# A change to a kernel

A Trainium2 kernel in Tile. Each change is traced through the code before it is run; then its result is given, and at the end why.

## The inputs

From the reference program:

~~~python
D_MODEL = 1024
BATCH = 1
SEQ = 1024
DEPTH = 1
MIX_WIDTH = D_MODEL
ATTN_WIDTH = MIX_WIDTH // 2
ATTN_HEADS = 8
ATTN_HEAD_DIM = ATTN_WIDTH // ATTN_HEADS
DILATED_PATTERNS = ((128, 1), (512, 4), (2048, 16))
ATTN_BLOCK = 128
ATTN_PAD_UNIT = ATTN_BLOCK * 16
HGRN_WIDTH = MIX_WIDTH - ATTN_WIDTH
HGRN_EXPAND = 128
HGRN_HEADS = HGRN_WIDTH // HGRN_EXPAND
HGRN_FDIM = HGRN_EXPAND
HGRN_IDIM = HGRN_WIDTH // HGRN_HEADS
HGRN_CHUNK = 64
D_FF = 2816
CONV_WIDTH = 3
NORM_EPS = 1e-6
IN_SIZES = (ATTN_WIDTH, ATTN_WIDTH, ATTN_WIDTH, HGRN_WIDTH, HGRN_WIDTH, HGRN_WIDTH, HGRN_WIDTH)
IN_TOTAL = sum(IN_SIZES)
IN_SPLITS = [sum(IN_SIZES[:j + 1]) for j in range(len(IN_SIZES) - 1)]
kernel_name = 'hybrid_dilated_attn_hgrn2_convglu'
_drawn_inputs = setup_inputs
def setup_inputs(seed: int = 0) -> dict:
    key = jax.random.key(seed)
    ks = jax.random.split(key, 13)
    f32 = jnp.float32
    nrm = lambda k, shape: jax.random.normal(k, shape, f32)
    return {
        'x': nrm(ks[0], (BATCH, SEQ, D_MODEL)),
        'norm1_g': 1.0 + 0.02 * nrm(ks[1], (DEPTH, D_MODEL)),
        'w_in': nrm(ks[2], (DEPTH, D_MODEL, IN_TOTAL)) * D_MODEL ** -0.5,
        'attn_norm_g': 1.0 + 0.02 * nrm(ks[3], (DEPTH, ATTN_WIDTH)),
        'hgrn_norm_g': 1.0 + 0.02 * nrm(ks[4], (DEPTH, HGRN_WIDTH)),
        'hgrn_lb_logits': 0.1 * nrm(ks[5], (DEPTH + 1, HGRN_WIDTH)),
        'w_out': nrm(ks[6], (DEPTH, MIX_WIDTH, D_MODEL)) * MIX_WIDTH ** -0.5,
        'norm2_g': 1.0 + 0.02 * nrm(ks[7], (DEPTH, D_MODEL)),
        'w_up': nrm(ks[8], (DEPTH, D_MODEL, 2 * D_FF)) * D_MODEL ** -0.5,
        'conv_w': nrm(ks[9], (DEPTH, CONV_WIDTH, D_FF)) * CONV_WIDTH ** -0.5,
        'conv_b': 0.02 * nrm(ks[10], (DEPTH, D_FF)),
        'w_down': nrm(ks[11], (DEPTH, D_FF, D_MODEL)) * D_FF ** -0.5,
        'final_norm_g': 1.0 + 0.02 * nrm(ks[12], (D_MODEL,)),
    }
def setup_inputs(seed=0):
    import zlib
    import numpy as np
    out = dict(_drawn_inputs(seed))
    spreads = {}
    factors = {'attn_norm_g': 4.947,
     'hgrn_norm_g': 8.0,
     'hgrn_lb_logits': 8.0,
     'norm2_g': 4.371,
     'conv_b': 6.374,
     'final_norm_g': 2.895}
    for name, (base, spread) in spreads.items():
        noise = np.random.default_rng([zlib.crc32(name.encode()), seed]).standard_normal(out[name].shape)
        drawn = base * np.exp(spread * noise) if base else spread * noise
        out[name] = __import__('jax').numpy.asarray(drawn.astype(out[name].dtype))
    for name, factor in factors.items():
        out[name] = (out[name] * factor).astype(out[name].dtype)
    return out
~~~

## The kernel

This version passes the check below. Parts that the changes do not touch are left out, as marked.

~~~python
import math
from contextlib import ExitStack
from itertools import islice
import concourse.bass as bass
import concourse.tile as tile
from concourse import mybir
from concourse._compat import with_exitstack
from concourse.masks import make_identity
F32 = mybir.dt.float32
F32R = mybir.dt.float32r
I32 = mybir.dt.int32
AF = mybir.ActivationFunctionType
ALU = mybir.AluOpType
PSUM = bass.MemoryType.PSUM
P = 128
SEQ = 1024
DM = 1024
NCT = DM // P
H2 = 512
NH = 8
DH = 64
NG = 4
NFF = 22
EPS = 1e-6
KS = 4
NPAIR = 10
BIG = 1e30
V_G1 = 0
V_AG = 8
V_HG = 12
V_LB = 16
V_G2 = 24
V_CW = 32
V_CB = V_CW + 3 * NFF
V_GF = V_CB + NFF
V_N = V_GF + 8
def f32(ap):
    return ap.bitcast(F32)
class Ring:
    def __init__(self, nc, pool, plan, tag="w", raws=5, depth=5, low=None):
        self.nc, self.pool, self.tag = nc, pool, tag
        self.RAWS, self.DEPTH, self.low = raws, depth, low or nc.gpsimd
        self.plan, self.at, self.live, self.n = list(plan), 0, {}, 0
        self.raws = 0
        self.aside = {}
        self.on_vector = ()
        self.order = self.pin = lambda ins: ins
        self.high = nc.scalar.copy
    def raw(self, src=None):
        t = self.pool.tile([P, H2], F32, tag=f"raw{self.tag}", name=f"raw{self.tag}{self.raws}", bufs=self.RAWS)
        self.raws += 1
        if src is not None:
            t = t[:, : src.shape[-1]]
            self.order(self.nc.sync.dma_start(t, src))
        return t
    def fill(self, count=99):
        while count and self.at < len(self.plan):
            key, src = self.plan[self.at]
            other = key in self.aside
            if (other and self.aside[key] is None) or (not other and self.n == self.DEPTH):
                return
            count -= 1
# ... lines 63 to 68 left out
            else:
                self.n += 1
                hi = self.pool.tile([P, H2], F32R, tag=f"{self.tag}hi", name=f"{self.tag}hi{i}", bufs=self.DEPTH)
                lo = self.pool.tile([P, H2], F32R, tag=f"{self.tag}lo", name=f"{self.tag}lo{i}", bufs=self.DEPTH)
            self.pin(self.high(hi[:, :w], raw))
            low = self.nc.vector if key in self.on_vector or key[0] in self.on_vector else self.low
            self.pin(low.tensor_sub(lo[:, :w], raw, f32(hi[:, :w])))
            self.live[key] = (hi, lo)
    def get(self, key):
        return self.live[key]
    def done(self, key):
        del self.live[key]
        self.n -= key not in self.aside
        self.fill()
class Mix:
    def __init__(self, nc, w):
        self.nc, self.w, self.g1 = nc, w, None
    def part(self, i):
        return self.w[:, H2 * i : H2 * (i + 1)]
    def a11(self, ring):
        self.g0, self.v0, self.v1 = (ring.raw(self.part(i)) for i in range(3))
        return self.g0
    def s1(self, ring):
        self.s = ring.raw()
        self.nc.vector.tensor_add(self.s, self.v0, self.v1)
        self.nc.vector.tensor_sub(self.v0, self.g0, self.v0)
        return self.s
    def s2(self, ring):
        self.nc.vector.tensor_sub(self.s, self.s, self.g0)
        return self.s
    def s3(self, ring):
        return self.v0
    def a12(self, ring):
        if self.g1 is None:
            self.g1 = ring.raw(self.part(3))
        return self.g1
    def s4(self, ring):
        self.nc.vector.tensor_sub(self.s, self.a12(ring), self.s)
        return self.s
    def a22(self, ring):
        return self.v1
class DownMix:
    def __init__(self, nc, pool, w, k, s, t, r, order):
        self.nc, self.pool, self.w, self.k, self.order = nc, pool, w, k, order
        self.s, self.t, self.r = s, t, r
    def load(self, f, i, t):
        self.order(self.nc.sync.dma_start(t, self.w[2 * self.k + f, :, i * H2 : (i + 1) * H2]))
        return t
    def a22(self, ring):
        self.s = self.load(1, 1, self.s)
        return self.s
    def s1(self, ring):
        self.load(0, 1, self.t)
        self.nc.vector.tensor_add(self.s, self.t, self.s)
        return self.s
    def a11(self, ring):
        self.load(0, 0, self.r)
        return self.r
    def s3(self, ring):
        self.nc.vector.tensor_sub(self.t, self.r, self.t)
        return self.t
    def s2(self, ring):
        self.nc.vector.tensor_sub(self.s, self.s, self.r)
        return self.s
    def a12(self, ring):
        self.load(1, 0, self.r)
        return self.r
    def s4(self, ring):
        self.nc.vector.tensor_sub(self.s, self.r, self.s)
        return self.s
class Fill:
    def __init__(self):
        self.q, self.credit = [], 0.0
    def add(self, *gens):
        self.q += gens
    def run(self, us=1e9):
        self.credit += us
        while self.q and self.credit > 0:
            c = next(self.q[0], None)
            if c is None:
                self.q.pop(0)
            else:
                self.credit -= c
        if us > 1e6:
            self.credit = 0.0
@with_exitstack
def hybrid_kernel(ctx: ExitStack, tc: tile.TileContext, xT, w_qk, w_tok, w_hg, w_out, w_up,
                  w_down, vecs, amask, hmask, out):
    nc = tc.nc
    PE, DVE, ACT, POOL = nc.tensor, nc.vector, nc.scalar, nc.gpsimd
    ctx.enter_context(tc.manual_schedule(engines={mybir.EngineType.PE}))
    def pool(name, side, **kw):
        return tc.tile_pool(name=name, bufs=1, side=side, reuse_waits="tile", **kw)
    cpool = ctx.enter_context(pool("const", "left"))
    ringp = ctx.enter_context(pool("ring", "left"))
    vec = cpool.tile([P, V_N], F32, name="vec")
    nc.scalar.dma_start(vec, vecs)
    ACT.preload_act_table_set("natural_log_exp_and_others")
    ones_r = cpool.tile([P, P], F32R, name="ones")
    ones = f32(ones_r)
    lb = cpool.tile([P, 96], F32, name="lb")
    epool = ctx.enter_context(pool("eps", "right"))
    eps_ = epool.tile([P, 120], F32, name="eps")
# ... lines 172 to 174 left out
    ident = rv.tile([P, P], F32, name="ident")
    R1T = rv.tile([P, P], F32, name="R1T")
# ... lines 177 to 182 left out
    def want(key, src):
        plan.append(((key, 0), src[:, 0:H2]))
        plan.append(((key, 1), src[:, H2 : 2 * H2]))
    def want_tok(key, g):
        for i in range(4):
            plan.append(((key, i), w_tok[g, i // 2, :, (i % 2) * H2 : (i % 2 + 1) * H2]))
    def want_iv(i):
        def piece(c):
            def load(ring):
                t = ring.raw()
                w = w_tok[2:4, c // 4, :, (c % 4) * 256 : (c % 4 + 1) * 256]
                ring.order(nc.sync.dma_start(t.rearrange("p (g n) -> p g n", g=2), w.rearrange("g p n -> p g n")))
                return t
            return load
        for c in range(NCT):
            plan.append(((("iv", i), c), piece(c)))
    def want_hg(kind, h):
        want((kind, h), w_hg[4 * {"hq": 0, "hf": 1, "hg": 2}[kind] + h])
    for i in range(2):
        for h in range(2):
            plan.append(((("qk", h), i), w_qk[h, :, i * H2 : (i + 1) * H2]))
    want_tok("V0", 0)
    for h in (2, 3):
# ... lines 206 to 216 left out
    HG = [(x, h, hf, hf == 1) for h in range(2) for x in ("hf", "hq", "hg") for hf in range(2)]
# ... lines 218 to 225 left out
    def out_order(hf, d):
        order = [(p, e) for p in range(2) for e in (d, d + 1)]
        return sorted(order, key=lambda x: x[1]) if (hf, d) == (0, 0) else order
    for hf in range(2):
        for d in range(0, NCT, 2):
            for part, e in out_order(hf, d):
                plan.append(((("out", hf, e), part), w_out[e, :, part * H2 : (part + 1) * H2]))
    def part(f, i):
        return w_up[f, :, H2 * i : H2 * (i + 1)]
# ... lines 235 to 241 left out
    ring = Ring(nc, ringp, plan)
    ring.on_vector = [("qk", 0), ("qk", 1), "V0"]
    def col(j):
        return vec[:, j : j + 1]
    def rstd(y, t, ss, inv):
        ACT.activation(t, ss, AF.Ln, bias=epst, scale=inv)
        ACT.activation(y, t, AF.Exp, scale=-0.5)
        ACT.activation(t, y, AF.Square)
        DVE.scalar_tensor_tensor(t, ss, EPS / inv, t, op0=ALU.add, op1=ALU.mult)
        ACT.activation(t, t, AF.Identity, bias=onehalf, scale=-0.5 * inv)
        DVE.tensor_mul(y, t, y)
        return y
    def rstd_part(y, t, ss, inv):
        ACT.activation(t, ss, AF.Ln, bias=epst, scale=inv)
        ACT.activation(y, t, AF.Exp, scale=-0.5)
        ACT.activation(t, y, AF.Square)
        DVE.scalar_tensor_tensor(t, ss, EPS / inv, t, op0=ALU.add, op1=ALU.mult)
        DVE.scalar_tensor_tensor(y, t, -3.0 / inv, y, op0=ALU.add, op1=ALU.mult)
        return y
    def parts_of(x, tile):
        hi, lo = tile("hi"), tile("lo")
        ACT.copy(hi, x)
        DVE.tensor_sub(lo, x, f32(hi))
        return hi, lo
    def sum_parts(ps, parts):
        for i, x in enumerate(parts):
            PE.matmul(ps, ones_r, x, start=(i == 0), stop=(i == len(parts) - 1))
    def rtile(name, dt=F32):
        return rv.tile([P, H2], dt, tag="r", name=name, bufs=8)
    def vtile(shape, dt, name):
        return rv.tile(shape, dt, tag="v", name=name, bufs=2)
    u_cm = pool("u", "left")
    up_ = u_cm.__enter__()
    uhi = up_.tile([P, NCT, SEQ], F32R, name="uhi")
    ulo = up_.tile([P, NCT, SEQ], F32R, name="ulo")
    R1 = up_.tile([P, SEQ], F32, name="R1")
    ps1_cm = pool("ps1", "left", space=PSUM)
    ps1 = ps1_cm.__enter__()
    def bank(tag, name):
        return ps1.tile([P, H2], F32, tag=tag, name=name, bufs=2)
    at_cm = pool("at", "right")
    at = at_cm.__enter__()
    drv_cm = tc.tile_pool(name="drv", bufs=1, space=bass.MemoryType.DRAM)
    drv = drv_cm.__enter__()
    def aside(i):
        t = at.tile([P, 2, H2], F32R, tag="k0", name=f"tw{i}", bufs=2)
        return t[:, 0], t[:, 1]
    ring.aside = {(("qk", 1), i): aside for i in range(2)}
    ring.aside["a12", 1] = None
    warm = bank("mm", "warm")
    def busy(n):
        for _ in range(n):
            PE.matmul(warm[:, :P], ones, ones, start=True, stop=True)
# ... lines 295 to 298 left out
    def load_x(hf, c):
        pin(nc.sync.dma_start(xts[hf][:, c], xT[c, :, halves[hf]]))
    sums = {}
    def scale_x(hf, c):
        t = halves[hf]
        x = xts[hf][:, c]
        pin(ACT.mul(uhi[:, c, t], x, col(V_G1 + c)))
        pin(DVE.scalar_tensor_tensor(ulo[:, c, t], x, col(V_G1 + c), f32(uhi[:, c, t]), op0=ALU.mult, op1=ALU.subtract))
    squares = {}
    def square_x(hf, c, order=lambda ins: ins):
        sq = squares[hf, c] = rtile(f"sq{hf}_{c}")
        order(ACT.activation(sq, xts[hf][:, c], AF.Square))
    def sum_x(hf, c, order=lambda ins: ins):
        if c == 1:
            sums[hf] = squares[hf, 0]
        order(DVE.tensor_add(sums[hf], sums[hf], squares[hf, c]))
    def rms1(hf):
        ss = bank("t", f"ss{hf}")
        PE.matmul(ss, ones, sums[hf], start=True, stop=True)
        st = bank("t", f"sst{hf}")
        for i in range(4):
            PE.matmul(st[:, i : i + 1], sums[hf][:, i * P : (i + 1) * P], ones[:, 0:1], start=True, stop=True)
        rstd(R1[:, halves[hf]], rtile(f"rt{hf}"), ss, 1.0 / DM)
        tm = rv.tile([P, 64], F32, name=f"rst{hf}")
        rstd(R1T[:, 4 * hf : 4 * hf + 4], tm[:, 0:4], st[:, 0:4], 1.0 / DM)
    ring.order = ring.pin = pin
    load_x(0, 0)
    ring.high = DVE.tensor_copy
    ring.fill(1)
    ring.high = ACT.copy
# ... lines 329 to 348 left out
    ring.order = ring.pin = lambda ins: ins
    def dense(key, hf, evac, last, tag="mm"):
        t = halves[hf]
        ps = bank(tag, f"p{key}{hf}".translate({ord(x): "_" for x in "(', )"}))
        for c in range(NCT):
            hi, lo = ring.get((key, c // 4))
# ... lines 355 to 360 left out
            busy(b[1])
            if last and c % 4 == 3:
                ring.done((key, c // 4))
            yield 0.65
        evac(ps)
    def tok(key, t, evac, last, tag="mm"):
        ps = bank(tag, f"p{key}_{t}")
        tk = slice(t * P, (t + 1) * P)
        for c in range(NCT):
            hi, lo = ring.get((key, c // 2))
            s = slice((c % 2) * 256, (c % 2 + 1) * 256)
            PE.matmul(ps[:, :256], uhi[:, c, tk], hi[:, s], start=(c == 0), stop=False)
            PE.matmul(ps[:, :256], uhi[:, c, tk], lo[:, s], start=False, stop=False)
            PE.matmul(ps[:, :256], ulo[:, c, tk], hi[:, s], start=False, stop=(c == NCT - 1))
            if last and c % 2 == 1:
                ring.done((key, c // 2))
            yield 0.33
        evac(t, ps)
    def two(kind, i, evac):
        key = f"{kind}_{i}"
        for e in range(2):
            o = bank("mm", f"p{key}_{e}")[:, :256]
            tk = slice((2 * i + e) * P, (2 * i + e + 1) * P)
            for c in range(NCT):
                hi, lo = ring.get((key, c // 2))
                s = slice((c % 2) * 256, (c % 2 + 1) * 256)
                PE.matmul(o, uhi[:, c, tk], hi[:, s], start=(c == 0), stop=False)
                PE.matmul(o, uhi[:, c, tk], lo[:, s], start=False, stop=False)
                PE.matmul(o, ulo[:, c, tk], hi[:, s], start=False, stop=(c == NCT - 1))
                if e and c % 2 == 1:
                    ring.done((key, c // 2))
                yield 0.33
            evac(2 * i + e, o)
    def tok_pair(i, evac, lag=2):
        ps = {}
        for k in range(NCT + lag):
            for e in range(2):
                c = k - e * lag
                if not 0 <= c < NCT:
                    continue
                if c == 0:
                    ps[e] = bank("mm", f"piv{i}_{e}")
                hi, lo = ring.get((("iv", i), c))
                tk = slice((2 * i + e) * P, (2 * i + e + 1) * P)
                PE.matmul(ps[e], uhi[:, c, tk], hi, start=(c == 0), stop=False)
                PE.matmul(ps[e], uhi[:, c, tk], lo, start=False, stop=False)
                PE.matmul(ps[e], ulo[:, c, tk], hi, start=False, stop=(c == NCT - 1))
                if e:
                    ring.done((("iv", i), c))
                yield 0.65
                if c == NCT - 1:
                    evac(2 * i + e, ps[e])
    fill = Fill()
    raw = {}
    iv = None
    if True:
        FAR, NEAR = 192, 256
        def by_residue(ap):
            return ap.rearrange("p (b l r) -> p b r l", l=32, r=4)
        def in_order(ap):
            return ap.rearrange("p (b r l) -> p b r l", l=32, r=4)
        nat = at.tile([P, SEQ], F32, tag="k0", name="nat", bufs=2)
        sel = at.tile([P, FAR + NEAR], F32, tag="P0", name="sel", bufs=2)
        mask = at.tile([P, FAR + NEAR], F32, name="mask")
        scratch = drv.tile([P, FAR + NEAR], F32, name="scratch")
        nat1 = at.tile([P, FAR + NEAR], F32, tag="P1", name="nat1", bufs=2)
        nc.sync.dma_start(nat1[:, 0:NEAR], amask[:, SEQ - NEAR :])
        nc.sync.dma_start(nat[0:32, 0:768], amask[0:P:4, 0:768])
        POOL.tensor_scalar(in_order(sel[:, FAR:]), by_residue(nat1[:, 0:NEAR]), DH ** 0.5, 0.0, op0=ALU.mult, op1=ALU.add)
        POOL.tensor_scalar(sel[0:32, 0:FAR], nat[0:32, 0:768:4], DH ** 0.5, 0.0, op0=ALU.mult, op1=ALU.add)
        nc.sync.dma_start(scratch[:, FAR:], sel[:, FAR:])
        nc.sync.dma_start(scratch[0:32, 0:FAR], sel[0:32, 0:FAR])
        for r in range(4):
            nc.sync.dma_start(mask[32 * r : 32 * r + 32, FAR:], scratch[r:P:4, FAR:])
            nc.sync.dma_start(mask[32 * r : 32 * r + 32, 0:FAR], scratch[0:32, 0:FAR])
        tri = [at.tile([P, 2, 2, P], F32, name=f"tri{i}") for i in range(2)]
        for t in tri:
            POOL.memset(t, 0.0)
        for v, n, inv in ((V_AG, 4, 1.0 / 512), (V_HG, 4, 1.0 / P), (V_G2, 8, 1.0 / DM), (V_GF, 8, 1.0 / DM)):
            pin(POOL.tensor_scalar(vec[:, v : v + n], vec[:, v : v + n], -0.5 * inv, 0.0, op0=ALU.mult, op1=ALU.add))
        qk = {}
        def qk_half(h, hf, last, tag="mm"):
            t = halves[hf]
            p, r0 = h // 2, 64 * (h % 2)
            def evac(ps):
                if p not in qk:
                    qk[p] = [at.tile([P, SEQ], F32, tag=x, name=f"{x}{p}", bufs=2) for x in ("qp", "kp")]
                qp, kp = qk[p]
                for dst, y in ((qp, slice(0, 64)), (kp, slice(64, 128))):
                    DVE.tensor_mul(in_order(dst[r0 : r0 + 64, t]), by_residue(ps[y]), by_residue(R1[y, t]))
            return dense(("qk", h), hf, evac, last, tag)
        def qk_block(h):
            return [qk_half(h, 0, False), qk_half(h, 1, True)]
        V = None
        vd = drv.tile([SEQ, NH * DH], F32, name="vd")
        def v_evac(g):
            def evac(t, ps):
                nonlocal V
                if V is None:
                    V = vtile([P, 8, NH, DH], F32, "V")
                x = at.tile([P, 256], F32, tag="vx", name=f"vx{g}_{t}", bufs=2)
                ACT.mul(x, ps[:, :256], R1T[:, t : t + 1])
                rows = vd[t * P : (t + 1) * P, 256 * g : 256 * g + 256]
                nc.scalar.dma_start(rows, x)
                dst = V[:, t, 4 * g : 4 * g + 4].rearrange("p h e -> p (h e)")
                for r in range(4):
                    nc.sync.dma_start(dst[32 * r : 32 * r + 32], rows.rearrange("(l r) e -> r l e", r=4)[r])
            return evac
        far_v = {}
        def load_far(p, kb):
            if kb == 0:
                far_v[p] = at.tile([P, 2, 4, P], F32, tag="vs", name=f"vs{p}", bufs=2)
            src = vd[H2 * kb : H2 * (kb + 1), P * p : P * (p + 1)]
            nc.sync.dma_start(far_v[p][:, kb], src.rearrange("(p r) e -> p r e", r=4))
        probs = {}
        def scores(p, b):
            qp, kp = qk[p]
            far = 32 * max(b - 1, 0)
            near = P if b == 0 else 2 * P
            k0 = (b + 1) * P - near
            n = far + near
            S = [bank("s", f"S{p}_{b}_{e}") for e in range(2)]
            rows = [slice(64 * e, 64 * e + 64) for e in range(2)]
            k4 = kp.rearrange("p (b r l) -> p r b l", r=4, l=32)
            for part in range(2 if far else 1):
                for r in range(4):
                    o = slice(32 * r, 32 * r + 32)
                    for e in range(2):
                        q = qp[rows[e], b * P + 32 * r : b * P + 32 * r + 32]
                        if part == 0:
                            PE.matmul(S[e][o, far:n], q, kp[rows[e], k0 : k0 + near], start=True, stop=True)
                        else:
                            PE.matmul(S[e][o, 0:far].rearrange("p (b l) -> p b l", l=32), q,
                                      k4[rows[e], r, 0 : b - 1], start=True, stop=True)
            m = mask[:, FAR - far :] if b else mask[:, FAR + P :]
            Ps = probs[p, b] = []
            for e in range(2):
                Pt = at.tile([P, FAR + NEAR], F32, tag=f"P{e}", name=f"P{p}_{b}_{e}", bufs=2)
                st = at.tile([P, 16], F32, tag="st", name=f"st{p}_{b}_{e}", bufs=8)
                DVE.tensor_tensor_reduce(Pt[:, :n], S[e][:, :n], m, -(DH ** -0.5), BIG * 3,
                                         op0=ALU.add, op1=ALU.min, accum_out=st[:, 0:1])
                ACT.activation(Pt[:, :n], Pt[:, :n], AF.Exp, bias=st[:, 0:1], scale=-1.0, accum_out=st[:, 2:3])
                DVE.reciprocal(st[:, 3:4], st[:, 2:3])
                POOL.tensor_scalar(Pt[:, :n], Pt[:, :n], st[:, 3:4], 1.0, op0=ALU.mult, op1=ALU.mult)
                Ps.append(Pt)
        near_t = {}
        far_t = None
        def turn(p, b):
            nonlocal far_t
            Ps = probs.pop((p, b))
            far = 32 * max(b - 1, 0)
            T = bank("t", f"Tn{p}_{b}").rearrange("p (e x q) -> p e x q", e=2, x=2)
            d = near_t[p, b] = at.tile([P, 2, 2, P], F32, tag="pl", name=f"pl{p}_{b}", bufs=5)
            x0 = 0 if b else 1
            for e in range(2):
                for x in range(x0, 2):
                    c = far + (x - x0) * P
                    PE.transpose(T[:, e, x], Ps[e][:, c : c + P], ident)
            ACT.copy(d[:, :, x0:], T[:, :, x0:])
            if not far:
                return
            T = bank("t", f"Tf{p}_{b}").rearrange("p (x e q) -> p x e q", e=2, x=2)
            parts = 1 + (far > P)
            for x in range(parts):
                for e in range(2):
                    PE.transpose(T[:, x, e], Ps[e][:, x * P : (x + 1) * P], ident)
            if b >= 4:
                if far_t is None:
                    far_t = at.tile([P, 2, 4, P], F32, tag="k0", name="far_t", bufs=2)
                    POOL.memset(far_t[96:P], 0.0)
                n = min(far, P)
                DVE.tensor_copy(far_t[0:n, :, b - 4], T[0:n, 0])
            if b % 4 >= 2:
                n = 32 * (b % 4 - 1)
                DVE.tensor_copy(tri[b // 4][0:n, :, b % 4 - 2], T[0:n, parts - 1])
        def values(p, hf):
            O = bank("o", f"O{p}_{hf}")
            v = far_v[p]
            O4 = O.rearrange("p (b q) -> p b q", b=4)
            rows = [slice(64 * e, 64 * e + 64) for e in range(2)]
            for i in range(4):
                b = 4 * hf + i
                t = near_t.pop((p, b))
                for x in (1, 0) if b else (1,):
                    for e in range(2):
                        PE.matmul(O4[rows[e], i], V[:, b - 1 + x, 2 * p + e], t[:, e, x], start=(i == 0 and x == 1), stop=False)
            for r in range(4):
                q = slice(32 * r, 32 * r + 32)
                if hf:
                    for e in range(2):
                        PE.matmul(O4[rows[e], :, q], v[:, 0, r, rows[e]], far_t[:, e, :, q], start=False, stop=False)
                for e in range(2):
                    PE.matmul(O4[rows[e], 2:, q], v[0:96, hf, r, rows[e]], tri[hf][0:96, e, :, q], start=False, stop=(r == 3))
            DVE.tensor_copy(raw[p, hf].rearrange("p (b l r) -> p b l r", l=32, r=4),
                            O.rearrange("p (b r l) -> p b l r", r=4, l=32))
        def iv_evac(t, ps):
            nonlocal iv
            if iv is None:
                iv = vtile([P, 8, 512], F32, "iv")
            ACT.mul(iv[:, t], ps, R1T[:, t : t + 1])
        all8 = range(8)
        v0 = [tok("V0", t, v_evac(0), t == 7, "mm" if t > 1 else "s") for t in all8]
        pairs = [[qk_half(h, hf, hf == 1, "o" if hf else "mm") for h in range(2)] for hf in range(2)]
        for h in (0, 0, 1, 1):
            next(pairs[0][h])
        for c in range(2, NCT):
            for g in pairs[0]:
                next(g)
        for c in range(NCT):
            for g in pairs[1]:
                next(g)
            if c == 2:
                rms1(0)
                for g in pairs[0]:
                    next(g, None)
                ring.fill()
        for c in range(NCT):
            square_x(1, c)
            if c:
                sum_x(1, c)
        fill.add(*v0[:3])
        fill.run()
        ring.on_vector = ["V1_0"] + [(x, h) for x in ("hf", "hq", "hg") for h in range(NG)]
        ring.on_vector += [(("out", 1, d), i) for d in range(NCT) for i in range(2)]
        scores(0, 0)
        fill.add(v0[3])
        fill.run()
        load_far(0, 0)
        rms1(1)
        for c in range(4):
            for hf in range(2):
                raw[c, hf] = rtile(f"raw_{c}_{hf}")
        fill.add(v0[4])
        fill.run()
        for g in pairs[1]:
            next(g, None)
        ivs = [tok_pair(i, iv_evac) for i in range(4)]
        twos = [two("V1", i, v_evac(1)) for i in range(4)]
        beside = [(v0[5:] + qk_block(2) + qk_block(3) + twos[:2], 39.3),
                  (qk_block(4) + qk_block(5) + twos[2:], 31.4),
                  (qk_block(6) + qk_block(7) + ivs[:1], 31.2),
                  (ivs[1:], 31.2)]
        ends = []
        for p in range(NH // 2):
            work, us = beside[p]
            fill.add(*work)
            for b in range(8):
                while ends:
                    values(*ends.pop())
                s = 8 * p + b + 1
                if s < 32:
                    scores(s // 8, s % 8)
                fill.run(us / 16)
                if b == 3:
                    load_far(p, 1)
                turn(p, b)
                if b == 6 and p < 3:
                    load_far(p + 1, 0)
                if b == 7:
                    fill.run()
                else:
                    fill.run(us / 16)
                if b % 4 == 3:
                    ends.append((p, b // 4))
        values(*ends.pop())
    drv_cm.__exit__(None, None, None)
    at_cm.__exit__(None, None, None)
    mix_cm = pool("mix", "right")
    mix = mix_cm.__enter__()
    attn_lo = mix.tile([P, 4, SEQ], F32R, name="attn_lo")
    rec_hi0 = mix.tile([P, 4, H2], F32R, name="rec_hi0")
    def gtile(name, dt=F32):
        return mix.tile([P, H2], dt, tag="g", name=name, bufs=4)
    attn_hi = vtile([P, 4, SEQ], F32R, "attn_hi")
    rec_hi = [rec_hi0, None]
    rec_lo = {}
    with pool("hg", "right") as hg:
        hm = hg.tile([P, P], I32, name="hm")
        nc.sync.dma_start(hm, hmask)
        def ht(tag, nm, bufs=1):
            return hg.tile([P, H2], F32, tag=tag, name=nm, bufs=bufs)
        def sigmoid(dst, src):
            ACT.activation(dst, src, AF.Exp, scale=-1.0)
            ACT.activation(dst, dst, AF.Ln, bias=1.0)
            ACT.activation(dst, dst, AF.Exp, scale=-1.0)
        gate = {}
        def f_half(h, hf, last):
            def evac(ps):
                nm = f"{h}_{hf}"
                A, B = ht("A", "A" + nm, 2), ht("B", "B" + nm, 2)
                DVE.tensor_mul(A, ps, R1[:, halves[hf]])
                DVE.tensor_scalar_max(A, A, -40.0)
                sigmoid(A, A)
                DVE.tensor_scalar(B, A, lb[:, 2 * NG + h : 2 * NG + h + 1], lb[:, NG + h : NG + h + 1],
                                  op0=ALU.mult, op1=ALU.add)
                ACT.activation(A, A, AF.Ln, bias=lb[:, h : h + 1], scale=lb[:, NG + h : NG + h + 1])
                gate[h, hf] = [A, B]
            return dense(("hf", h), hf, evac, last)
        def q_half(h, hf, last):
            def evac(ps):
                nm = f"{h}_{hf}"
                E, F = ht("E", "E" + nm, 2), ht("F", "F" + nm)
                DVE.tensor_mul(E, ps, R1[:, halves[hf]])
                DVE.tensor_scalar_max(F, E, -40.0)
                sigmoid(F, F)
                DVE.tensor_mul(E, E, F)
                gate[h, hf].append(E)
            return dense(("hq", h), hf, evac, last)
        G = {}
        def g_half(h, hf, last):
            def evac(ps):
                nm = f"{h}_{hf}"
                g_, F = gtile("G" + nm) if h < 2 else rtile("G" + nm), ht("F", "Fg" + nm)
                DVE.tensor_mul(g_, ps, R1[:, halves[hf]])
                DVE.tensor_scalar_max(F, g_, -40.0)
                sigmoid(F, F)
                POOL.tensor_mul(g_, g_, F)
                G[h, hf] = g_
            return dense(("hg", h), hf, evac, last)
        def attn_norm(hf):
            t = halves[hf]
            acc, s2 = gtile(f"asq{hf}"), gtile(f"asq{hf}_s")
            ACT.activation(acc, raw[0, hf], AF.Square)
            for c in range(1, 4):
                ACT.activation(s2, raw[c, hf], AF.Square)
                DVE.tensor_add(acc, acc, s2)
            parts = parts_of(acc, lambda x: (attn_hi if x == "hi" else attn_lo)[:, 0, t])
            yield
            ss = bank("t", f"ass{hf}")
            sum_parts(ss, parts)
            R = rstd_part(acc, s2, ss, 1.0 / 512)
            yield
            for c in range(4):
                if c == 2:
                    yield
                a = raw[c, hf]
                DVE.scalar_tensor_tensor(a, a, col(V_AG + c), R, op0=ALU.mult, op1=ALU.mult)
                ACT.copy(attn_hi[:, c, t], a)
                DVE.tensor_sub(attn_lo[:, c, t], a, f32(attn_hi[:, c, t]))
            yield
        lg = vec[:, V_LB : V_LB + 2 * NG]
        tm = hg.tile([P, NG], F32, name="lb_m")
        e01 = hg.tile([P, 2 * NG], F32, name="lb_e")
        DVE.tensor_tensor(tm, lg[:, 0:NG], lg[:, NG : 2 * NG], op=ALU.max)
        DVE.tensor_sub(e01[:, 0:NG], lg[:, 0:NG], tm)
        DVE.tensor_sub(e01[:, NG : 2 * NG], lg[:, NG : 2 * NG], tm)
        ACT.activation(e01, e01, AF.Exp)
        DVE.tensor_add(tm, e01[:, 0:NG], e01[:, NG : 2 * NG])
        DVE.reciprocal(tm, tm)
        DVE.tensor_mul(lb[:, 0:NG], e01[:, 0:NG], tm)
        DVE.tensor_scalar(lb[:, NG : 2 * NG], lb[:, 0:NG], -1.0, 1.0, op0=ALU.mult, op1=ALU.add)
        DVE.tensor_scalar(lb[:, 2 * NG : 3 * NG], lb[:, 0:NG], 1.0, -1.0, op0=ALU.mult, op1=ALU.add)
        AT = hg.tile([P, 4, P], F32, name="AT")
        POOL.memset(AT, 0.0)
        state = {}
        def recur(h, hf):
            A, B, E = gate.pop((h, hf))
            nm = f"{h}_{hf}"
            C = ht("C", "C" + nm)
            C3 = C.rearrange("p (c t) -> p c t", c=4)
            for c in range(4):
                s = slice(c * P, (c + 1) * P)
                DVE.tensor_tensor_scan(C[:, s], ones, A[:, s], 0.0, op0=ALU.mult, op1=ALU.add)
            sm = hg.tile([P, 12], F32, tag="sm", name=f"sm{nm}", bufs=2)
            DVE.tensor_copy(sm[:, 0:4], C3[:, :, 63])
            DVE.tensor_copy(sm[:, 4:8], C3[:, :, 127])
            DVE.tensor_sub(sm[:, 8:12], sm[:, 4:8], sm[:, 0:4])
            ex = hg.tile([P, 12], F32, tag="ex", name=f"ex{nm}", bufs=2)
            order = tc.keep_in_program_order if (h, hf) == (3, 1) else lambda ins: ins
            order(ACT.activation(ex, sm, AF.Exp))
            A3 = A.rearrange("p (c t) -> p c t", c=4)
            DVE.tensor_sub(A3, C3, sm[:, 0:4].unsqueeze(2).to_broadcast([P, 4, P]))
            order(ACT.activation(C, A, AF.Exp))
            order(ACT.activation(A, A, AF.Exp, scale=-1.0))
            DVE.tensor_mul(E, E, C)
            DVE.tensor_mul(B, B, A)
            yield
            psA = bank("s", f"psA{nm}")
            psK = bank("t", f"psK{nm}")
            for c in range(4):
                s = slice(c * P, (c + 1) * P)
# ... lines 742 to 750 left out
            yield
            psU = bank("s", f"psU{nm}")
            n = 3 if hf else 4
            for c in range(n):
                s = slice(c * P, (c + 1) * P)
                PE.matmul(psU[:, s], kT[:, s], iv[:, 4 * hf + c, h * P : (h + 1) * P], start=True, stop=True)
            U = ht("rs_m", f"U{nm}").rearrange("p (c t) -> p c t", c=4)
# ... lines 758 to 767 left out
            if hf == 0:
                state[h] = hg.tile([P, P], F32, tag="carry", name=f"carry{h}", bufs=2)
                POOL.tensor_copy(state[h], U[:, 3])
            yield
            psO = bank("o", f"psO{nm}")
            for c in range(4):
                s = slice(c * P, (c + 1) * P)
                no_state = hf == 0 and c == 0
                PE.matmul(psO[:, s], AT[:, c], iv[:, 4 * hf + c, h * P : (h + 1) * P], start=True, stop=no_state)
                if not no_state:
                    PE.matmul(psO[:, s], E[:, s], st[:, c], start=False, stop=True)
            sq, ss = ht("rs_m", f"hsq{nm}"), hg.tile([P, 12], F32, tag="sm", name=f"hss{nm}", bufs=2)
            for c in range(4):
                s = slice(c * P, (c + 1) * P)
                ACT.activation(sq[:, s], psO[:, s], AF.Square, accum_out=ss[:, c : c + 1])
            R = rstd_part(ss[:, 4:8], ss[:, 8:12], ss[:, 0:4], 1.0 / P)
            on = ht("rs_y", f"on{nm}")
            DVE.tensor_mul(on.rearrange("p (c v) -> p c v", c=4), psO.rearrange("p (c v) -> p c v", c=4),
                           R.unsqueeze(2).to_broadcast([P, 4, P]))
            yield
            psT = bank("t", f"psT{nm}")
            for c in range(4):
                s = slice(c * P, (c + 1) * P)
# ... lines 791 to 795 left out
        def split_rec(hf):
            if hf == 1:
                rec_hi[1] = vtile([P, 4, H2], F32R, "rec_hi1")
            for h in range(NG):
                g_ = G.pop((h, hf))
                rec_lo[h, hf] = (gtile if hf else rtile)(f"rl{h}_{hf}", F32R)
                ACT.copy(rec_hi[hf][:, h], g_)
                DVE.tensor_sub(rec_lo[h, hf], g_, f32(rec_hi[hf][:, h]))
        def weave(chain, us, n, other=None, skip=0):
            for i, _ in enumerate(chain):
                fill.run(us / n)
                if other and i >= skip:
                    next(other, None)
            fill.run()
        half = {"hf": f_half, "hq": q_half, "hg": g_half}
        fill.add(*[half[x](h, hf, last) for x, h, hf, last in HG])
        place = {x[:3]: i + 1 for i, x in enumerate(HG)}
        steps = []
        def rec_steps(h, hf):
            chain = iter(())
            def first():
                nonlocal chain
                chain = recur(h, hf)
                next(chain)
            yield first
            while True:
                yield lambda: next(chain, None)
        for n, (h, hf) in enumerate(((0, 0), (0, 1), (1, 0), (1, 1), (2, 0), (3, 0), (2, 1), (3, 1))):
# ... lines 824 to 830 left out
        done = 0
        fill.run(0.1)
        def play(end):
            nonlocal done
            while steps and steps[0][0] < end:
                at, f = steps.pop(0)
                fill.run(5.2 * (at - done))
                done = at
                f()
            fill.run(5.2 * (end - done))
            done = end
        play(len(HG))
        fill.run()
        u_cm.__exit__(None, None, None)
        hp_cm = pool("hres", "left")
        hp = hp_cm.__enter__()
        h_ = hp.tile([P, NCT, SEQ], F32, name="h")
        op_cm = pool("op", "left")
        op = op_cm.__enter__()
        def otile(tag, name, bufs, dt=F32):
            return op.tile([P, H2], dt, tag=tag, name=name, bufs=bufs)
        accs = {}
        def out_pair(hf, d0):
            t = halves[hf]
            ps, xr = {}, {}
            for part, d in out_order(hf, d0):
                key = ("out", hf, d)
                if part == 0:
                    xr[d] = otile("g", f"xr{hf}_{d}", 2)
                    nc.sync.dma_start(xr[d], xT[d, :, t])
                    ps[d] = bank({(1, 0): "s", (1, 2): "o", (1, 6): "s"}.get((hf, d0), "mm"), f"po{hf}_{d}")
                hi, lo = ring.get((key, part))
                for c in range(4):
# ... lines 864 to 866 left out
                    else:
                        mhi, mlo = rec_hi[hf][:, c], rec_lo[c, hf]
                    PE.matmul(ps[d], hi[:, s], mhi, start=(part == 0 and c == 0), stop=False)
                    PE.matmul(ps[d], hi[:, s], mlo, start=False, stop=False)
                    PE.matmul(ps[d], lo[:, s], mhi, start=False, stop=(part == 1 and c == 3))
                    if c == 3:
                        ring.done((key, part))
# ... lines 874 to 890 left out
        play(len(HG) + 8)
        fill.run()
        split_rec(1)
    u2_cm = [pool(f"u2{hf}", "left") for hf in range(2)]
    u2 = [None, None]
    def norm2(hf):
        t = halves[hf]
        ss = bank("t", f"ss2_{hf}")
        sum_parts(ss, accs[hf])
        yield
        if hf:
            y, tt = otile("cv", "r2y_1", 2), otile("w", "r2t_1", 1)
        else:
            y, tt = (n2p.tile([P, H2], F32, name=f"r2{x}_0") for x in "yt")
        R = rstd_part(y, tt, ss, 1.0 / DM)
        for c in range(NCT):
            if hf:
                uf = uf1[c] = atile(f"uf2_1_{c}")
            else:
                uf = n2p.tile([P, H2], F32, tag="uf", name=f"uf2_0_{c}", bufs=2)
# ... lines 911 to 915 left out
    def operand(hf, n, tag):
        hi = u2p[hf].tile([P, n, H2], F32R, tag=tag + "h", name=f"{tag}h{hf}")
        lo = u2p[hf].tile([P, n, H2], F32R, tag=tag + "l", name=f"{tag}l{hf}")
        return [(hi[:, c], lo[:, c]) for c in range(n)]
    u2p = [u2_cm[0].__enter__()]
    u2[0] = operand(0, NCT, "b1")
    fill.add(*[out_pair(1, d) for d in range(0, NCT, 2)])
    fill.run(6.0)
    with pool("n2", "left") as n2p:
        weave(norm2(0), 37.5, 2)
    mix_cm.__exit__(None, None, None)
    rv_cm.__exit__(None, None, None)
    u2p.append(u2_cm[1].__enter__())
    b12 = operand(1, KS, "b12")
    u2[1] = b12 + operand(1, NCT - KS, "b22")
    b11, b21, b22 = u2[0][0:KS], u2[0][KS : 2 * KS], u2[1][KS : 2 * KS]
    T = {x: operand(1, KS, f"T{x}") for x in (1, 2, 3)}
    OPS = ("B11", "B21", "B22", "T1", "T2", "T3", "T4")
    dram_cm = tc.tile_pool(name="acts", bufs=1, space=bass.MemoryType.DRAM)
    dram = dram_cm.__enter__()
    spill = {(x, k): dram.tile([P, H2], F32, name=f"sp{x}_{k}") for k in range(NPAIR) for x in OPS}
    spill |= {(f, hf): dram.tile([P, H2], F32, name=f"sp_{f}_{hf}") for f in range(2) for hf in range(2)}
# ... lines 938 to 940 left out
    def atile(name, dt=F32):
        return ff.tile([P, H2], dt, tag="a", name=name, bufs=10)
    ring.on_vector = ["s1", "s2", "s3", "s4"] + [(x, f) for x in ("a11", "a12", "a21", "a22") for f in range(2)]
    ring.aside["a12", 1] = lambda i: tuple(atile(f"{x}w{i}", F32R) for x in ("ahi", "alo"))
    ring.fill()
    def prod(ps, key, rhs, start, stop, last):
        hi, lo = ring.get(key)
        for n, (bhi, blo) in enumerate(rhs):
            s = slice(n * P, (n + 1) * P)
            PE.matmul(ps, hi[:, s], bhi, start=(start and n == 0), stop=False)
            PE.matmul(ps, hi[:, s], blo, start=False, stop=False)
            PE.matmul(ps, lo[:, s], bhi, start=False, stop=(stop and n == len(rhs) - 1))
        if last:
            ring.done(key)
    def plain(f, which, hf, last, ps):
        for i, x in enumerate(("a11", "a12") if which == "g" else ("a21", "a22")):
            prod(ps, (x, f), u2[hf][i * KS : (i + 1) * KS], i == 0, i == 1, last)
    gates, acts = {}, {}
    def out_dma(key, x, order=lambda ins: ins):
        order(nc.scalar.dma_start(spill[key], x))
# ... lines 961 to 964 left out
        def tap(j, dst, x):
            DVE.scalar_tensor_tensor(dst, x, col(V_CW + j * NFF + f), dst, op0=ALU.mult, op1=ALU.add)
# ... lines 967 to 976 left out
    def pair_sums(k, order=lambda ins: ins):
        fa, fb = 2 * k + 2, 2 * k + 3
        a11, a12, a21, a22 = (acts.pop(x) for x in ((fa, 0), (fa, 1), (fb, 0), (fb, 1)))
        for key, x in (("B11", a11), ("B21", a21), ("B22", a22)):
            out_dma((key, k), x, order)
        t1, t2, t4 = (atile(f"t{x}_{k}") for x in (1, 2, 4))
        for key, x, a, b in (("T1", t1, a12, a11), ("T2", t2, a22, t1), ("T3", a12, a22, a12), ("T4", t4, a21, t2)):
            order(DVE.tensor_sub(x, a, b))
            out_dma((key, k), x, order)
            yield
    def gate(f, hf, pg):
        g = otile("g", f"g{f}_{hf}", 2)
        ACT.copy(g, pg)
        return g
    def plain_conv(f, hf, g, pv):
        conv(f, hf, g, g, lambda: pv)
    def split(pair, x):
        ACT.copy(pair[0], x)
        DVE.tensor_sub(pair[1], x, f32(pair[0]))
    uf1 = {}
    def sum_123(c):
        x12, x22 = uf1[c], uf1[KS + c]
        t3 = otile("wq"[c % 2], f"t3_{c}", 1)
        DVE.tensor_sub(t3, x22, x12)
        for part in b11[c]:
            DVE.tensor_sub(x12, x12, f32(part))
        split(T[1][c], x12)
        split(T[3][c], t3)
        DVE.tensor_sub(x22, x22, x12)
        split(T[2][c], x22)
    def sum_4(c):
        x12, x22 = uf1[c], uf1[KS + c]
        hi, lo = b21[c]
        DVE.tensor_sub(x12, f32(hi), x22)
        DVE.tensor_add(x12, x12, f32(lo))
    n2 = norm2(1)
    p0 = {"g": bank("mm", "p0g"), "v": bank("mm", "p0v")}
    plain(0, "g", 0, False, p0["g"])
    next(n2)
    next(n2)
    plain(0, "v", 0, False, p0["v"])
    p1 = bank("s", "p1g0")
    plain(1, "g", 0, False, p1)
    tc.keep_in_program_order(ACT.preload_act_table_set("gelu_and_others"))
    for c in range(2):
        sum_123(c)
    plain_conv(0, 0, gate(0, 0, p0["g"]), p0["v"])
    q0 = {"g": bank("s", "p1g"), "v": bank("o", "p1v")}
    for which in "gv":
        plain(0, which, 1, True, q0[which])
    plain_conv(0, 1, gate(0, 1, q0["g"]), q0["v"])
    p1 = {("g", 0): p1, ("g", 1): bank("o", "p1g1")}
    plain(1, "g", 1, True, p1["g", 1])
    g1 = [gate(1, hf, p1["g", hf]) for hf in range(2)]
    for hf in range(2):
        sum_123(2 + hf)
        p1["v", hf] = bank("t", f"p1v{hf}")
        plain(1, "v", hf, hf == 1, p1["v", hf])
        plain_conv(1, hf, g1[hf], p1["v", hf])
    T[4] = operand(1, KS, "b12")
    def last_sums():
        for c in range(KS):
            sum_4(c)
            if c % 2:
                yield
        for c in range(KS):
            split(T[4][c], uf1[c])
        yield
    ps1_cm.__exit__(None, None, None)
    with pool("ps2", "left", space=PSUM) as ps2:
        def bank2(name):
            return ps2.tile([P, H2], F32, tag="u", name=name, bufs=8)
        def up(f, sums):
# ... lines 1050 to 1054 left out
            for i in (1, 2, 5, 6, 7, 3, 4) if f == 2 else (1, 5, 6, 7, 2, 3, 4):
# ... lines 1056 to 1066 left out
                elif i == 7:
                    DVE.tensor_add(w, ps[7], v)
                    DVE.tensor_add(u, ps[7], u)
                elif i == 2 and f > 2:
                    DVE.tensor_add(g0, ps[2], g0)
                elif i == 3:
                    DVE.tensor_add(v, ps[3], v)
            def end(order=lambda ins: ins):
                def val0():
                    order(DVE.tensor_add(u, ps[4], u))
                    return u
                conv(f, 0, g0, g0, val0, order)
                conv(f, 1, v, v, lambda: w, order)
# ... lines 1080 to 1093 left out
        X_ = dx.tile([P, 6, H2], F32, name="x")
        W01 = dx.tile([P, 8, H2], F32R, name="w01")
        STAGES = (("a22", "T4"), ("s1", "T1"), ("a11", "B11"), ("s3", "T3"), ("s2", "T2"), ("a12", "B21"),
                  ("s4", "B22"))
        r21, r11 = ([dw.tile([P, H2], F32, tag=x, name=f"{x}_{n}", bufs=NPAIR) for n in range(NPAIR)] for x in ("r21", "r11"))
        r22 = [dw.tile([P, H2], F32, tag="r22", name=f"r22_{n}", bufs=NPAIR) for n in range(NPAIR)]
# ... lines 1100 to 1102 left out
        for n, (key, _) in enumerate(first):
# ... lines 1104 to 1110 left out
        for key, _ in acts01[0] + acts01[1]:
            feed.aside[key] = lambda i: tuple(atile(f"{x}{i}", F32R) for x in ("ahi", "alo"))
        ring.low = DVE
        ring.order = feed.order = tc.keep_in_program_order
        for _ in range(4):
# ... lines 1116 to 1120 left out
        for _ in sums:
            pass
        X = [None] * KS
        late = []
        def h_at(i, j, d):
            return h_[:, KS * i + d, halves[j]]
        def add(i, j, d, x):
            DVE.tensor_add(h_at(i, j, d), x, h_at(i, j, d))
# ... lines 1129 to 1143 left out
        def final(k):
            t = pieces[k]
            w = t.stop - t.start
            ss = bank2(f"ssf{k}")
            if k == 2:
                for i in range(4):
                    PE.matmul(ss[:, :w], ones, facc[k][i], start=(i == 0), stop=(i == 3))
            else:
                sum_parts(ss[:, :w], facc[k])
            R, tt = (ttile(x, f"rf{x}_{k}", 2) for x in "yt")
            rstd_part(R[:, :w], tt[:, :w], ss[:, :w], 1.0 / DM)
            yield
            for d in range(NCT):
                DVE.scalar_tensor_tensor(h_[:, d, t], h_[:, d, t], col(V_GF + d), R[:, :w], op0=ALU.mult, op1=ALU.mult)
                if k == 2 and d >= 6:
                    (nc.sync if d % 2 else nc.scalar).dma_start(out[d, :, t], h_[:, d, t])
                elif d % 2:
                    q = nc.scalar if k == 2 and d == 3 else nc.sync
                    q.dma_start(out[d - 1 : d + 1, :, t].rearrange("d p t -> p d t"), h_[:, d - 1 : d + 1, t])
                yield
        def down_piece(k, tail):
# ... lines 1165 to 1167 left out
            for d in range(NCT):
                down_block(d, t, f"pdl{k}_{d}")
                i = d - 4 if d >= 6 and k == 2 else d % 2
                if facc[k][i] is None:
                    facc[k][i] = ttile(f"acc{i}", f"facc{k}_{i}", 2)[:, :w]
                    ACT.activation(facc[k][i], h_[:, d, t], AF.Square)
                else:
                    sq = ttile("sq", f"sqf{k}_{d}", 4)[:, :w]
                    ACT.activation(sq, h_[:, d, t], AF.Square)
                    (POOL if k == 2 and d % 2 == 0 else DVE).tensor_add(facc[k][i], facc[k][i], sq)
                if d >= 4:
                    next(tail, None)
# ... lines 1180 to 1184 left out
        for x, y in STAGES:
# ... lines 1186 to 1189 left out
                def ttile(tag, name, bufs, dt=F32):
                    return otile(tags[tag][0], name, tags[tag][1], dt)
# ... lines 1192 to 1194 left out
            for k in range(NPAIR):
# ... lines 1196 to 1203 left out
                feed.done((y, k))
                if last and k:
                    next(tail, None)
                for _ in range(-(-len(late) // (NPAIR - k))):
                    late.pop(0)()
            to = {"a22": ((1, 0),), "s1": ((0, 1), (1, 1)), "a11": ((0, 0),), "s3": ((1, 0), (1, 1)),
                  "s2": ((0, 1), (1, 0), (1, 1)), "a12": ((0, 0),), "s4": ((0, 1),)}[x]
            for d in range(KS):
# ... lines 1212 to 1215 left out
                elif x == "s2":
                    DVE.tensor_add(X[d], ps[d], X[d])
                    src = X[d]
                late += [lambda a=(i, j, d, src): add(*a) for i, j in to]
            if x in ("a12", "s4"):
                while late:
                    late.pop(0)()
        for cm in down_cm[:0:-1]:
            cm.__exit__(None, None, None)
        tp_cm = pool("tail", "left")
        tp = tp_cm.__enter__()
        def ttile(tag, name, bufs, dt=F32):
            return tp.tile([P, H2], dt, tag=tag, name=name, bufs=bufs)
# ... lines 1229 to 1231 left out
        for _ in final(2):
# ... lines 1233 to 1239 left out
_ARGS = ["xT", "w_qk", "w_tok", "w_hg", "w_out", "w_up", "w_down", "vecs", "amask", "hmask"]
# ... lines 1241 to 1246 left out
    def blocks(w, n):
        return c(w.reshape(8, P, n, P).transpose(2, 1, 0, 3)).reshape(n, P, 1024)
# ... lines 1249 to 1267 left out
def kernel(**inputs):
# ... lines 1269 to 1276 left out
    for name in _ARGS:
        v = lay[name]
        arrays[f"in_{name}_dram"] = v
        args.append(nc.dram_tensor(f"in_{name}_dram", v.shape, _mybir.dt.from_np(v.dtype), kind="ExternalInput").ap())
    args.append(nc.dram_tensor("out_0_dram", (8, P, SEQ), F32, kind="ExternalOutput").ap())
# ... lines 1282 to 1287 left out
~~~

## The check

Each version is built for the chip and then run in the instruction-level simulator with its race detector on. The run must end, and the outputs must be finite and agree with the reference within bounds. A version can fail by a data race, a semaphore race, a deadlock, NaN or inf, wrong values, a read of memory that it has not written, or a refusal by the build. The simulator fills memory that was never written with NaN and refuses most reads of bytes that still belong to an earlier tile. Tile gives a tile its slot at its first write; tiles of one tag take their slots in the order in which the code first writes them, while other ready work may be reordered; a deadlock over slots is found when the kernel is built. The race detector takes semaphore waits and drains, with what follows from them, as order. Queue order serves between TensorE's matmuls and transposes, except in the row-tile case below; on another engine it does not order a compute instruction's write after an earlier compute instruction's read, whatever the distance. It also counts as data races, when nothing orders them, two engines on one PSUM bank and 32-partition quadrant, reads included; two matmuls from different row tiles of one tiling mode into one bank and quadrant; and two Pool instructions in which different Q7 cores both read or both write the same 16 partitions, the cores being counted from each operand's start partition. A wait on an engine's compute instruction covers its earlier compute instructions. Most reads of SBUF or PSUM bytes last written under another tensor's name are refused, padding included.

## Change 1, to the kernel above

~~~diff
--- before.py
+++ after.py
@@ -479,7 +479,7 @@
             near = P if b == 0 else 2 * P
             k0 = (b + 1) * P - near
             n = far + near
-            S = [bank("s", f"S{p}_{b}_{e}") for e in range(2)]
+            S = [bank(("to" if b % 2 else "ss")[e], f"S{p}_{b}_{e}") for e in range(2)]
             rows = [slice(64 * e, 64 * e + 64) for e in range(2)]
             k4 = kp.rearrange("p (b r l) -> p r b l", r=4, l=32)
             for part in range(2 if far else 1):
@@ -582,7 +582,8 @@
         fill.run()
         ring.on_vector = ["V1_0"] + [(x, h) for x in ("hf", "hq", "hg") for h in range(NG)]
         ring.on_vector += [(("out", 1, d), i) for d in range(NCT) for i in range(2)]
-        scores(0, 0)
+        for b in range(2):
+            scores(0, b)
         fill.add(v0[3])
         fill.run()
         load_far(0, 0)
@@ -604,24 +605,26 @@
         for p in range(NH // 2):
             work, us = beside[p]
             fill.add(*work)
-            for b in range(8):
-                while ends:
-                    values(*ends.pop())
-                s = 8 * p + b + 1
-                if s < 32:
-                    scores(s // 8, s % 8)
-                fill.run(us / 16)
-                if b == 3:
+            for j in range(4):
+                if p or j:
+                    while ends:
+                        values(*ends.pop())
+                    for b in range(2):
+                        scores(p, 2 * j + b)
+                fill.run(us / 8)
+                if j == 2:
                     load_far(p, 1)
-                turn(p, b)
-                if b == 6 and p < 3:
-                    load_far(p + 1, 0)
-                if b == 7:
+                turn(p, 2 * j)
+                fill.run(us / 12)
+                turn(p, 2 * j + 1)
+                if j == 3:
                     fill.run()
+                    if p < 3:
+                        load_far(p + 1, 0)
                 else:
-                    fill.run(us / 16)
-                if b % 4 == 3:
-                    ends.append((p, b // 4))
+                    fill.run(us / 24)
+                if j % 2:
+                    ends.append((p, j // 2))
         values(*ends.pop())
     drv_cm.__exit__(None, None, None)
     at_cm.__exit__(None, None, None)
~~~

### Trace

1. The diff, hunk by hunk.
   - In `scores`, the tags of the two S banks change. They were `"s"` twice for every b. Now even b takes `"s","s"` and odd b takes `"t"` for e=0 and `"o"` for e=1. The PSUM tags touched are s, t and o of `ps1`, two slots each.
   - Before `fill.add(v0[3])`, `scores(0, 0)` becomes `scores(0, 0)` and `scores(0, 1)`. This touches two S pairs, `probs[0, 0]` and `probs[0, 1]`, and the P0, P1 and st tags.
   - The main loop goes by pairs of blocks, j = 0..3. The order is `values`, two `scores`, `fill`, `turn`, `fill`, `turn`, `fill`. `load_far(p, 1)` moves to j == 2, `load_far(p + 1, 0)` moves after `fill.run()` at j == 3, and `ends` is appended on odd j.

2. Bank budget. `bank` uses `bufs=2` for each of mm, s, t and o. Each tile is [P, 512] float32, which is 2 KiB or one bank. Four tags times two slots fill all 8 banks, and the diff adds no tag, so the space holds. Every tile of S is still one bank, and n is at most 192 + 256 = 448 columns, below 512.

3. P0 and P1 slots, with two score blocks in flight. `sel` (tag P0) and `nat1` (tag P1) each take a slot first, then P0_0 and P0_1 follow with `bufs=2`. P0_0_0 takes the free second slot. P0_0_1 takes the slot of `sel` or `nat1`, whose last readers are the POOL scaling and the DMAs into `scratch`, all traced earlier. These do not depend on later PE work. In the loop, `turn` for both blocks precedes the next two `scores`, so at most two blocks are live. The st tag has 8 slots for four live tiles. These close.

4. Data needed by the early `scores(0, 1)`. Here b=1, far = 32 * max(0, 0) = 0, near = 256, k0 = 0 and n = 256. The queries are columns 128..255 and the keys are 0..255 of `qk[0]`. Both lie in the first half of the sequence, written by the evac of `pairs[0]` after `rms1(0)`. The mask slice is `mask[:, 192:]`, 256 columns, matching n. No unwritten operand appears here.

5. Who holds the t slots when `scores(0, 1)` is traced? `rms1(0)` used `ss0` and `sst0`. Their readers are the `rstd` chains, which need only those matmuls. Both slots can be released, so S0_1_0 on t gets one.

6. Who holds the o slots at that point? The pairs are built by `pairs = [[qk_half(h, hf, hf == 1, "o" if hf else "mm") for h in range(2)] for hf in range(2)]`. The two generators of `pairs[1]` therefore call `ps = bank(tag, ...)` with tag o.
   - The loop `for c in range(NCT): for g in pairs[1]: next(g)` runs each generator 8 times. Inside `dense`, each trip of c ends in `yield 0.65`, so 8 calls trace all eight trips and stop at the eighth yield.
   - `evac(ps)` stands after the loop and needs a ninth call.
   - The ninth call is `for g in pairs[1]: next(g, None)`, which stands after `scores(0, ...)`, `load_far(0, 0)`, `rms1(1)` and `fill.add(v0[4])`.
   - Some matmul lines of `dense` are left out, but the bank call, the yield and the evac are printed.
   When `scores(0, 1)` writes S0_1_1, both o slots belong to the h=0 and h=1 tiles of half 1, and neither has been evacuated. S0_1_1 is the third tile of tag o.

7. Can the evacuation run ahead of `scores(0, 1)`? DVE is not in the manual schedule, so an evac whose inputs are ready might move forward. The evac is `DVE.tensor_mul(..., by_residue(ps[y]), by_residue(R1[y, t]))` with `t = halves[1]`. R1 of half 1 is written by `rstd(R1[:, halves[hf]], ...)` in `rms1(1)`. That chain starts from `ss`, which `PE.matmul(ss, ones, sums[hf], start=True, stop=True)` writes. So the evac needs a TensorE instruction traced after `scores(0, 1)`.

8. Can that TensorE instruction pass the blocked one? The kernel enters `tc.manual_schedule(engines={mybir.EngineType.PE})`, so TensorE instructions keep the order of the code. The Trainium skill's TensorE page also states that MATMULs start and complete in program order, with only weight loads pulled ahead. In `scores(0, 1)`, part 0, r=0, the e=0 matmul writes S0_1_0 and the next one writes S0_1_1, so the block falls on the second matmul of that block.
   The cycle is:
   - the S0_1_1 matmul waits for a slot of o;
   - the slot waits for the half-1 evac on DVE;
   - the evac waits for R1 of half 1;
   - R1 waits for the `rms1(1)` matmul;
   - that matmul stands behind the S0_1_1 matmul on TensorE.

9. Would the old code meet this? It called only `scores(0, 0)` there, with both S tiles on tag s. `v0[0]` and `v0[1]` had used s, and `fill.run()` drained them with evacs that need R1T of the first half only. Tag o was not requested until `values`, after the ninth call. The new request for o is what closes the cycle; `scores(0, 0)` itself still goes through on s.

10. The remaining places, briefly.
    - In the steady loop, `values` on o runs before `scores`, and its `DVE.tensor_copy` frees the bank without later PE work.
    - The tags of odd blocks on t are read by `tensor_tensor_reduce` before `turn` asks for t again. That reduce needs no later matmul, so t turns over.
    - `near_t` has 5 slots. Before `values` there are four live tiles per half, popped before the next two, so it fits.
    - `far_v[p]` part 1 is loaded at j == 2, and `values(p, 1)` comes after j == 3. `values(p, 0)` runs at the start of j == 2 and reads `v[0:96, 0]` only.
    - `load_far(1, 0)` after `fill.run()` still precedes `values(1, 0)`. The V1 rows for p=2 are drained by the end of p=1.

11. Weighing. Memory contents, shapes and later slot turnover show no fault. The one finding is the o slot at the early `scores(0, 1)`. It needs no unlucky timing, because every link is either a data dependence, a slot release or TensorE code order. It is met before the main loop begins. The forecast is a deadlock over PSUM slots, reported when the kernel is built.

Verdict before the run: it deadlocks (chance of passing: 4 in 100).

### Result

The version deadlocked.

~~~text
DeadlockException: Deadlock detected!
Tile whi9_735 (needed by I-737, InstTensorCopy from kernel.py::73) is waiting for a slot of tag 'whi' of pool 'ring' (bufs=5); all of that tag's slots are held by whi4_336, whi5_342, whi6_348, whi7_357, whi8_387.
Tile raww14_920 (needed by I-921, InstDMACopy from kernel.py::54) is waiting for a slot of tag 'raww' of pool 'ring' (bufs=5); all of that tag's slots are held by raww10_745, raww11_757, raww12_769, raww13_902, raww9_733.
Tile S0_1_1_537 (needed by I-539, InstMatmult from kernel.py::491) is waiting for a slot of tag 'o' of pool 'ps1' (bufs=2); all of that tag's slots are held by p__qk___0_1_287, p__qk___1_1_291.
If the tiles on a line above must be live at the same time, raise bufs= for their tag or give some of them another tag.
  line 1285, in kernel: with _tile.TileContext(nc) as tc:
~~~

## Trying a fix

Step 8's cycle, with its slot holders found in step 6: S0_1_1_537, needed by matmul I-539, waits for tag `o`, held by p__qk___0_1_287 and p__qk___1_1_291. Only `scores(0, 1)` must move, to after the ninth `pairs[1]` call; its `to` tags and the paired loop stay.

~~~diff
--- before.py
+++ after.py
@@ -583,6 +583,5 @@
         ring.on_vector = ["V1_0"] + [(x, h) for x in ("hf", "hq", "hg") for h in range(NG)]
         ring.on_vector += [(("out", 1, d), i) for d in range(NCT) for i in range(2)]
-        for b in range(2):
-            scores(0, b)
+        scores(0, 0)
         fill.add(v0[3])
         fill.run()
@@ -596,4 +595,5 @@
         for g in pairs[1]:
             next(g, None)
+        scores(0, 1)
         ivs = [tok_pair(i, iv_evac) for i in range(4)]
         twos = [two("V1", i, v_evac(1)) for i in range(4)]
~~~

At its new place, `scores(0, 1)` follows the TensorE work of `rms1(1)`, so both half-1 evacuations can free `o`; the readers of its two statistics tiles free `t`. Both blocks still precede the paired loop, with two P slots per e and four of eight `st` slots in use. The ring waits likely clear with TensorE. The remaining risk is a second fault in that loop, where `t` and `o` are shared, though every S bank is freed by its reduce without later matmuls. Chance of passing: 88 in 100.

The patched version passed the check.

The run confirms that tracing `scores(0, 1)` after both half-1 evacuations lets the build order the program and the check pass; the patched version was not run on a chip. The patch cures the fault and gives up only the early issue of that block. The try's "must move" is too strong: moving `rms1(1)` and the ninth `pairs[1]` calls ahead of `scores(0, 1)` would break the same cycle. The message's ring waits were read from partly left-out lines.

## Why change 1 failed

A request for a PSUM slot whose first write is a TensorE instruction deadlocks when the release of every slot of its tag depends on a TensorE instruction that the code places behind that write. This follows from `bufs=2` in `bank` and from `tc.manual_schedule`, which keeps TensorE in code order. Before the change, the early block took both banks from tag `s`, and no further tile of tag `o` was requested until the half-1 evacuations had been traced.

On a chip. The build stops while the instructions are being ordered, so no program exists and nothing reaches a chip.

The trace in hindsight. The forecast of the trace was right. Steps 6 to 8 decided it: the ninth call, the dependence of the evac on `rms1(1)`, and TensorE code order.

Step 3 says wrongly that `P0_0_1` takes the slot of `sel` or `nat1`. By `tag=f"P{e}"` and `name=f"P{p}_{b}_{e}"` that tile belongs to block 0 and has tag P1, whose second slot is still free, just as `P0_0_0` has the second slot of P0. The tiles that need the slots of `sel` and `nat1` are those of block 1, `P0_1_0` and `P0_1_1`. The conclusion of the step stands.

Step 9 says that tag o "was not requested until `values`". The tiles of `pairs[1]` had requested it before that; what holds is that the old code made no further request for it until `values`.

The inner matmul lines of `dense` are left out; step 6 says so and rests on the printed yield and evac. The patched version passed with the paired loop and the new tags in place, so the later turnover of t, o, P0 and P1 closes as well.

To carry over. When a tile request is moved to another PSUM tag in a kernel whose TensorE order is fixed, list which generators still hold that tag's slots at each call, and check that their evacuation needs no TensorE instruction traced later.
